# A change to a kernel

A Trainium2 kernel in Tile. Each change is traced through the code before it is run; then its result is given, and at the end why.

## The inputs

From the reference program:

~~~python
D_MODEL = 1024
BATCH = 1
SEQ = 512
DEPTH = 2
CHUNK = 64
N_EVEN = (DEPTH + 1) // 2
N_ODD = DEPTH // 2
EPS = 1e-6
POOL_WINDOWS = (2, 4, 8, 16)
POOL_GROUP = D_MODEL // 8
POOL_WIDTH = POOL_GROUP * len(POOL_WINDOWS)
SC_WIDTH = D_MODEL // 2
SC_GROUPS = 8
CONV_WIDTH = 3
AB_IN = POOL_WIDTH + 3 * SC_WIDTH
AB_OUT = POOL_WIDTH + SC_WIDTH
GLA_HEADS = 4
GLA_DK = D_MODEL // 2
GLA_DV = D_MODEL
GLA_HK = GLA_DK // GLA_HEADS
GLA_HV = GLA_DV // GLA_HEADS
GLA_RANK = 16
GLA_TAU = 16.0
GLA_IN = 2 * GLA_DK + 2 * GLA_DV + GLA_RANK
D_FF = 2816
kernel_name = "hybrid_pool_shortconv_gla_convffn"
_drawn_inputs = setup_inputs
def setup_inputs(seed: int = 0) -> dict:
    key = jax.random.key(seed)
    ks = jax.random.split(key, 24)
    nrm = jax.random.normal
    f = jnp.float32
    return {
        "x": nrm(ks[0], (BATCH, SEQ, D_MODEL), f),
        "mix_norm": 1.0 + 0.02 * nrm(ks[1], (DEPTH, D_MODEL), f),
        "ffn_norm": 1.0 + 0.02 * nrm(ks[2], (DEPTH, D_MODEL), f),
        "ab_w_in": nrm(ks[3], (N_EVEN, D_MODEL, AB_IN), f) * D_MODEL ** -0.5,
        "pool_w": nrm(ks[4], (N_EVEN, len(POOL_WINDOWS), POOL_GROUP, POOL_GROUP), f) * POOL_GROUP ** -0.5,
        "pool_b": 0.02 * nrm(ks[5], (N_EVEN, POOL_WIDTH), f),
        "pool_scale": 1.0 + 0.02 * nrm(ks[6], (N_EVEN, POOL_WIDTH), f),
        "sc_conv_w": nrm(ks[7], (N_EVEN, CONV_WIDTH, SC_WIDTH), f) * CONV_WIDTH ** -0.5,
        "sc_conv_b": 0.02 * nrm(ks[8], (N_EVEN, SC_WIDTH), f),
        "ab_w_out": nrm(ks[9], (N_EVEN, AB_OUT, D_MODEL), f) * AB_OUT ** -0.5,
        "gla_w_in": nrm(ks[10], (N_ODD, D_MODEL, GLA_IN), f) * D_MODEL ** -0.5,
        "gla_w_g2": nrm(ks[11], (N_ODD, GLA_RANK, GLA_DK), f) * GLA_RANK ** -0.5,
        "gla_b_g": 0.1 * nrm(ks[12], (N_ODD, GLA_DK), f),
        "gla_norm": 1.0 + 0.02 * nrm(ks[13], (N_ODD, GLA_HV), f),
        "gla_w_out": nrm(ks[14], (N_ODD, GLA_DV, D_MODEL), f) * GLA_DV ** -0.5,
        "ffn_w_up": nrm(ks[15], (DEPTH, D_MODEL, 2 * D_FF), f) * D_MODEL ** -0.5,
        "ffn_conv_w": nrm(ks[16], (DEPTH, CONV_WIDTH, D_FF), f) * CONV_WIDTH ** -0.5,
        "ffn_conv_b": 0.02 * nrm(ks[17], (DEPTH, D_FF), f),
        "ffn_w_down": nrm(ks[18], (DEPTH, D_FF, D_MODEL), f) * D_FF ** -0.5,
        "final_norm": 1.0 + 0.02 * nrm(ks[19], (D_MODEL,), f),
    }
def setup_inputs(seed=0):
    import zlib
    import numpy as np
    out = dict(_drawn_inputs(seed))
    spreads = {}
    factors = {'ffn_norm': 2.883,
     'pool_b': 3.753,
     'pool_scale': 4.369,
     'sc_conv_b': 4.108,
     'gla_b_g': 3.266,
     'gla_norm': 6.956,
     'ffn_conv_b': 4.32,
     'final_norm': 2.848}
    for name, (base, spread) in spreads.items():
        noise = np.random.default_rng([zlib.crc32(name.encode()), seed]).standard_normal(out[name].shape)
        drawn = base * np.exp(spread * noise) if base else spread * noise
        out[name] = __import__('jax').numpy.asarray(drawn.astype(out[name].dtype))
    for name, factor in factors.items():
        out[name] = (out[name] * factor).astype(out[name].dtype)
    return out
~~~

## The kernel

This version passes the check below. Parts that the changes do not touch are left out, as marked.

~~~python
from contextlib import ExitStack
import concourse.bass as bass
import concourse.tile as tile
from concourse import mybir
from concourse._compat import with_exitstack
F32 = mybir.dt.float32
F32R = mybir.dt.float32r
I32 = mybir.dt.int32
RSQRT_BITS = float(0x5F3759DF)
AF = mybir.ActivationFunctionType
ALU = mybir.AluOpType
P = 128
T = 512
D = 1024
KD = D // P
DFF = 2816
NF = DFF // P
WINDOWS = (2, 4, 8, 16)
CHUNK = 64
NCH = T // CHUNK
NTT = T // P
HEADS = 4
EPS = 1e-6
VG = 1040
RANK = 16
STACK = 96
VG_COLS = (272, 256, 256, 256)
VG_K = ((3, 3, 2), (4, 4), (4, 4), (4, 4))
WBLK = 1024
WPITCH = WBLK + 64
SKEW = 19
VG_SKEW = 48
NBIG = 41
NSIDE = 8
AHEAD = 1
H = T // 2
HK = KD // 2
QUARTER = HK * P
TILE_ORDER = (0, 4, 1, 5, 2, 6, 3, 7)
UNIT = 1.364
MM = 0.2272
PAIR = 7 * UNIT
PLAIN = 8 * UNIT
NORM = 0.46
PE_AT = {"p1": 0, "p2": 1, "p6": 3, "p5": 5, "p7": 6, "p4": 9, "p3": 11}
LEFT = {
    "p1": ("a1", 0), "p2": ("a1", 1), "p6": ("s2", 0), "p5": ("s31p", 1), "p7": ("s31p", 0), "p4": ("a2", 1),
    "p3": ("a2", 0),
}
DOWN_SEVEN = ("p1", "p2", "p6", "p5", "p7", "p3", "p4")
PE_AT_FIRST = {"p1": 0, "p2": 1, "p3": 2, "p6": 3, "p5": 4, "p7": 7, "p4": 9}
PE_AT_LAST = {"p1": 0, "p2": 1, "p6": 3, "p5": 5, "p7": 6, "p3": 7, "p4": 8}
NPLAIN = NF - KD
DOWN_K = (7, 7)
DOWN_AT = (0, 7)
NDOWN = 6
COLS = {}
_n = 0
for _name, _w in (
    ("mix0", 8), ("mix1", 8), ("ffn0", 8), ("ffn1", 8), ("fin", 8),
    ("pool_b", 4), ("pool_scale", 4), ("sc_w", 12), ("sc_b", 4),
    ("b_g", 4), ("gnorm", 2),
    ("fw0", 66), ("fw1", 66), ("fb0", 22), ("fb1", 22),
):
    COLS[_name] = _n
# ... lines 66 to 72 stand in the diff
    big = ctx.enter_context(tc.tile_pool(name="big", bufs=NBIG))
    wp = ctx.enter_context(tc.tile_pool(name="wp", bufs=3))
    wsp = ctx.enter_context(tc.tile_pool(name="wsp", bufs=4))
    hp = ctx.enter_context(tc.tile_pool(name="hp", bufs=2))
    sp = ctx.enter_context(tc.tile_pool(name="sp", bufs=2))
    ps = ctx.enter_context(tc.tile_pool(name="ps", bufs=8, space=bass.MemoryType.PSUM))
    def slot(dt=F32, name="s"):
        return big.tile([P, T], dt, tag="s", name=name)
    stage = {}
    def open_stage(name, bufs=NSIDE):
        if "stack" in stage:
            stage["stack"].close()
        stage["stack"] = ctx.enter_context(ExitStack())
        stage[name] = stage["stack"].enter_context(tc.tile_pool(name=name, bufs=bufs))
    def side(dt=F32, name="s"):
        return stage["side"].tile([P, T], dt, tag="s", name=name)
    open_stage("side")
    def half(name):
        return hp.tile([P, H], F32, tag="h", name=name)
    def bank(name="ps"):
        return ps.tile([P, T], F32, tag="ps", name=name)
    xall = cp.tile([P, KD * T], F32, tag="x", name="xall")
    x3 = xall.rearrange("p (k t) -> p k t", k=KD)
    x = [xall[:, k * T : (k + 1) * T] for k in range(KD)]
    xh = [cp.tile([P, T], F32R, tag=f"xh{k}", name=f"xh{k}") for k in range(KD)]
    xl = [cp.tile([P, T], F32R, tag=f"xl{k}", name=f"xl{k}") for k in range(KD)]
    colt = cp.tile([P, NCOLS], F32, tag="cols", name="colt")
    def col(name, i=0):
        c = COLS[name] + i
        return colt[:, c : c + 1]
    gains = cp.tile([P, KD], F32, tag="gains", name="gains")
    lead = []
    def lead_load(k0, k1):
        raw = wp.tile([P, WBLK], F32, tag="raw", name="raw_lead")[:, : (k1 - k0) * T]
        for c in (slice(0, 2 * P), slice(2 * P, T)) if k0 == 0 else (slice(0, (k1 - k0) * T),):
            nc.sync.dma_start(raw[:, c], w_lead[:, k0 * T + c.start : k0 * T + c.stop])
        lead.append((raw, k0, k1))
    def x_load(k):
        nc.sync.dma_start(x[k], xT[k * P : (k + 1) * P, :])
    nc.scalar.dma_start(gains, gain0)
    x_load(0)
    lead_load(0, 1)
    lead_load(1, 2)
    x_load(1)
    x_load(2)
    lead_load(2, 4)
    x_load(3)
    x_load(4)
    lead_load(4, 6)
    x_load(5)
    x_load(6)
    lead_load(6, 8)
    x_load(7)
    nc.sync.dma_start(colt, cols)
    cp.tile([P, 32], F32, tag="gap", name="gap")
    ones = cp.tile([P, P], F32, tag="ones", name="ones")
    V.memset(ones, 1.0)
    ones_r = cp.tile([P, P], F32R, tag="ones_r", name="ones_r")
    V.tensor_copy(ones_r, ones)
    warm_in = sp.tile([P, 1], F32, tag="warm", name="warm_in", bufs=1)
    S.activation(warm_in, ones[:, 0:1], AF.Abs_reciprocal_sqrt)
    warm = ps.tile([P, T], F32, tag="ps", name="warm")
    def warm_up(n):
        for i in range(n):
            PE.matmul(warm[:, :P], ones, ones, start=True, stop=True)
    warm_up(8)
    eps_t = cp.tile([P, 1], F32, tag="eps", name="eps_t")
    V.memset(eps_t, EPS)
    half3 = cp.tile([P, 1], F32, tag="half3", name="half3")
    V.memset(half3, 1.5)
    ident = cp.tile([P, P], F32, tag="ident", name="ident")
    G.memset(ident, 1.0)
    G.affine_select(ident, ident, [[-1, P]], ALU.is_equal, 0.0, base=0, channel_multiplier=1)
    inv = cp.tile([P, 16], F32, tag="inv", name="inv")
    for t in range(16):
        G.memset(inv[:, t : t + 1], 1.0 / (t + 1))
    def f32(ap):
        return ap.bitcast(F32)
    def split(hi, lo, src):
        S.activation(hi, src, AF.Copy)
        V.tensor_tensor(lo, src, f32(hi), ALU.subtract)
    def down_blocks():
        yield from ((j, k0, kt) for k0, kt in zip(DOWN_AT, DOWN_K) for j in range(4))
        yield from ((j, k0, kt) for j in range(4, KD) for k0, kt in zip(DOWN_AT, DOWN_K))
    def weight_order():
        for j in range(4):
            for b in (4 + j, 8 + j, j):
                yield w_ab[b], KD, P
        for j in TILE_ORDER:
            yield w_abo[j], KD, P
        for l in range(2):
            for j, k0, kt in down_blocks():
                yield w_dn[l, j, :, k0 * P : (k0 + kt) * P], kt, P, SKEW * (l == 1 and j == KD - 1)
            if l == 0:
                off = 0
                for n, ks in zip(VG_COLS, VG_K):
                    for kt in ks:
                        yield w_vg[:, off : off + kt * n], kt, n, VG_SKEW
                        off += kt * n
                for j in TILE_ORDER:
                    yield w_go[j], KD, P
# ... lines 174 to 178 left out
    def fetch_steps():
        src, kt, n, *skew = next(order)
# ... lines 181 to 183 left out
        raw = wp.tile([P, WBLK], F32, tag="raw", name="raw")[:, :m]
        loads.append(nc.sync.dma_start(raw, src).ins)
        parts = []
        def high():
            parts.append(wsp.tile([P, WPITCH], F32R, tag="hi", name="hi")[:, h0 : h0 + m])
            S.activation(parts[0], raw, AF.Copy)
        def low():
            parts.append(wsp.tile([P, WPITCH], F32R, tag="lo", name="lo")[:, h0 : h0 + m])
            V.tensor_tensor(parts[1], raw, f32(parts[0]), ALU.subtract)
            ready.append([t.rearrange("p (k n) -> p k n", k=kt) for t in parts])
# ... lines 194 to 207 left out
    def after(n, fn):
        pending.append((done[0] + n, fn))
# ... lines 210 to 216 left out
    def accumulate(out, wh, wl, ah, al, first=True, last=True, step=None, cut=0, loose=False):
# ... lines 218 to 222 left out
        for i, (w, a) in enumerate(((wh, ah), (wh, al), (wl, ah))):
            for k in range(n):
                PE.matmul(
                    out, w[:, k, :], a[k], start=first and i == 0 and k == 0, stop=last and i == 2 and k == n - 1,
                    skip_group_check=loose,
# ... lines 228 to 230 left out
    def project(rhs_h, rhs_l, fl, advance=True, cut=0):
        h, l = weights()
        o = bank(fl)
# ... lines 234 to 237 left out
    def pre_split(k, gname):
        done = S.activation(xh[k], x[k], AF.Copy, scale=col(gname, k))
        V.scalar_tensor_tensor(xl[k], x[k], col(gname, k), f32(xh[k]), ALU.mult, ALU.subtract)
        return done.ins
    def square_acc(k, acc, ts=slice(0, T)):
        if k == 0 and ts.start == 0:
            S.activation(acc[:, ts], x[0][:, ts], AF.Square)
            return
        sq = slot(name="sq")
        S.activation(sq[:, ts], x[k][:, ts], AF.Square)
        V.tensor_tensor(acc[:, ts], acc[:, ts], sq[:, ts], ALU.add)
    def rsqrt_small(dst, ssum, n, width, between=None):
        v = sp.tile([P, n], F32, tag=f"v{n}", name="v")
        V.tensor_scalar(v, ssum, 1.0 / width, EPS, ALU.mult, ALU.add)
        y = sp.tile([P, n], F32, tag=f"y{n}", name="y")
        S.activation(y, ssum, AF.Abs_reciprocal_sqrt, bias=eps_t, scale=1.0 / width)
        if between:
            between()
        t = sp.tile([P, n], F32, tag=f"t{n}", name="t")
        V.tensor_tensor(t, y, v, ALU.mult)
        V.scalar_tensor_tensor(t, t, -0.5, y, ALU.mult, ALU.mult)
        V.scalar_tensor_tensor(dst, t, 1.5, y, ALU.add, ALU.mult)
    def norm_wide(acc, width, name="rs"):
# ... lines 261 to 263 left out
        def totals():
            b.append(bank("ss"))
            PE.matmul(b[0], ones_r, ah, start=True, stop=False)
            PE.matmul(b[0], ones_r, al, start=False, stop=True)
        return rs, (
            lambda: S.activation(ah, acc, AF.Copy),
            lambda: V.tensor_tensor(al, acc, f32(ah), ALU.subtract),
            totals,
            lambda: S.activation(y, b[0], AF.Abs_reciprocal_sqrt, bias=eps_t, scale=1.0 / width),
            lambda: S.activation(t, y, AF.Square),
            lambda: V.scalar_tensor_tensor(t, b[0], width * EPS, t, ALU.add, ALU.mult),
            lambda: S.activation(t, t, AF.Identity, bias=half3, scale=-0.5 / width),
            lambda: V.tensor_tensor(rs, t, y, ALU.mult),
        )
    def spread_small(y, n):
        b = bank("bc")[:, : n * P]
        for c in range(n):
            PE.matmul(
                b[:, c * P : (c + 1) * P], y[:, c : c + 1].broadcast_to([P, P]), ident, start=True, stop=True
            )
        return b
    def sums(acc, c0=0, n=NTT):
        b = bank("ss")
        for c in range(n):
            PE.matmul(b[:, c : c + 1], acc[:, (c0 + c) * P : (c0 + c + 1) * P], ones[:, 0:1], start=True, stop=True)
        return b
    def norm_rows(acc, first, second):
        y4 = sp.tile([P, NTT], F32, tag="y4", name="y4")
        rs = slot(name="rs")
        after(first, lambda: rsqrt_small(y4, sums(acc)[:, :NTT], NTT, D))
        after(second, lambda: S.activation(rs, spread_small(y4, NTT), AF.Copy))
        return y4, rs
    def conv_steps(u, wname, bname, j, nj):
        acc = []
        def tap(i):
            if i == 0:
                acc.append(slot(name="cacc"))
                S.activation(acc[0], u, AF.Identity, bias=col(bname, j), scale=col(wname, 2 * nj + j))
            else:
                a = acc[0][:, i:]
                V.scalar_tensor_tensor(a, u[:, : T - i], col(wname, (2 - i) * nj + j), a, ALU.mult, ALU.add)
# ... lines 305 to 313 left out
    lo_t, hi_t = slice(0, H), slice(H, T)
    k1, k2 = range(HK), range(HK, KD)
    def mix_parts(i, gname, minus_gain):
        m = {}
        def scale():
            m["x"] = slot(name="xg")
            S.activation(m["x"], x[i], AF.Copy, scale=col(gname, i))
# ... lines 321 to 326 left out
        def sums():
# ... lines 328 to 330 left out
            gain, minus = col(gname, i + HK), minus_gain[:, i : i + 1]
# ... lines 332 to 334 left out
        def high():
            m["h"] = {}
            for n in (1, 0):
                m["h"][n] = slot(F32R, "th")
                S.activation(m["h"][n], m["t"][n], AF.Copy)
# ... lines 340 to 346 left out
        return scale, first_sum, sums, high, low
    def operands(mixed):
        def of_x(ks, ts):
            return [xh[k][:, ts] for k in ks], [xl[k][:, ts] for k in ks]
        def of_mix(n, ts):
            return [mixed[i][n][0][:, ts] for i in k1], [mixed[i][n][1][:, ts] for i in k1]
# ... lines 353 to 358 left out
    def at(t, fn):
        events.append((t, len(events), fn))
    planned = (mybir.EngineType.PE, mybir.EngineType.DVE, mybir.EngineType.Activation)
    tail = {}
    def run_plan():
        steps = sorted(events, key=lambda e: e[:2])
        events.clear()
        with tc.manual_schedule(engines=set(planned)):
            for n, (_, _, fn) in enumerate(steps):
# ... lines 368 to 380 left out
    def seven_weights(src, base, pool, sums, behind=False, lead=None, later=0.0, begin=(26.0, 20.0, 15.4, 9.7), early=0.0):
        w = {}
        def load_sum():
            s31 = w["s31"] = stage[pool].tile([P, WBLK], F32, tag="sum", name="s31", bufs=sums)
            part = src[:, None, D : D + QUARTER].broadcast_to([P, 2, QUARTER])
            nc.sync.dma_start(s31.rearrange("p (a n) -> p a n", a=2), part)
        def add_sum():
            part = src.rearrange("p (a n) -> p a n", a=4)[:, 0:4:3, :]
            G.dma_start(w["s31"].rearrange("p (a n) -> p a n", a=2), part, accum_op=ALU.add)
        def load_left():
            w["raw", 0] = wp.tile([P, WBLK], F32, tag="raw", name="raw")
            nc.sync.dma_start(w["raw", 0], src[:, :D])
        def load_right():
            w["raw", 1] = wp.tile([P, WBLK], F32, tag="raw", name="raw")
            nc.sync.dma_start(w["raw", 1][:, QUARTER:], src[:, D + QUARTER :])
        def tiles(kind, wide):
            if wide:
                return wsp.tile([P, WPITCH], F32R, tag=kind, name=kind)[:, SKEW : SKEW + WBLK]
            tag, bufs = "s" + kind[0], 2 if pool == "up" else 1
            return stage[pool].tile([P, T + 64], F32R, tag=tag, name=tag, bufs=bufs)[:, SKEW : SKEW + T]
        def high(name, src, wide=True):
            h = tiles("hi", wide)
            S.activation(h, src(), AF.Copy)
            w[name] = (h, src)
        def low(name, wide=True):
            h, src = w[name]
            lo = tiles("lo", wide)
            V.tensor_tensor(lo, src(), f32(h), ALU.subtract)
# ... lines 409 to 416 left out
            V.tensor_tensor(s2, w["raw", 0][:, QUARTER:], s2, ALU.subtract)
# ... lines 418 to 428 left out
        if pool == "up":
            when = (*when[:7], *((2.2, 1.5, 4.4) if lead is not None else (0.4, 1.5, 3.3)))
        if pool == "gla":
            when = (-6.75, -4.35, -2.1, -1.6, -0.9, -0.2, 0.5, 4.4, 1.5, 5.3)
        if lead is not None and lead < 2:
# ... lines 434 to 436 left out
        for n, (t, step) in enumerate(zip(when, steps)):
            at(base + t + ((0, 0, 1.2, 1.2, 0.6, 0.6)[lead or 0] if 3 <= n <= 6 else later if n == 0 else 0.0) - (early if n < 7 else 0.0), step)
        return w
    def seven_product(w, b, ops, name, out, first, ts, only=None, low_last=False):
        if out not in b:
            b[out] = bank("st" + out)
        piece, side = LEFT[name]
        ks = [slice(side * QUARTER + k * P, side * QUARTER + (k + 1) * P) for k in range(HK)]
        h, lo = w[piece]
        ah, al = ops[name]()
        for i in range(3) if only is None else (only,):
            wt, a = ((h, ah), (lo, ah), (h, al))[i] if low_last else ((h, ah), (h, al), (lo, ah))[i]
            for k in range(HK):
                PE.matmul(
                    b[out][:, ts], wt[:, ks[k]], a[k],
                    start=first and i == 0 and k == 0, stop=i == 2 and k == HK - 1,
                    skip_group_check=True,
                )
    def negated(gname, t):
        minus = sp.tile([P, HK], F32, tag="mg", name="minus_gain", bufs=1)
        at(t, lambda: V.tensor_scalar(minus, colt[:, COLS[gname] + HK : COLS[gname] + KD], -1.0, None, ALU.mult))
        return minus
    def mix_out(name, gname, acc, lead, fetched):
# ... lines 460 to 464 left out
        def part(n, ks, first, last):
            if first:
                o[n] = (bank(name), *ready.pop(0))
            out, h, lo = o[n]
            accumulate(out, h[:, ks, :], lo[:, ks, :], y_h[ks], y_l[ks], first, last, loose=True)
        for ks, first in ((slice(0, 6), True), (slice(6, KD), False)):
            for n in range(lead):
                at(t, lambda n=n, ks=ks, first=first: part(n, ks, first, not first))
                t += 3 * (ks.stop - ks.start) * MM
                ends[n] = t
        for n in range(lead, KD):
            at(t, lambda n=n: part(n, slice(0, KD), True, True))
# ... lines 477 to 482 left out
        sq = {}
        def outputs(n, j, e):
            def low():
                V.scalar_tensor_tensor(xl[j], x[j], col(gname, j), f32(xh[j]), ALU.mult, ALU.subtract)
            def square():
                sq[n] = acc if n == 0 else slot(name="sq")
                S.activation(sq[n], x[j], AF.Square)
                if 0 < n < KD - 1 and n != 2:
                    G.dma_start(acc if n % 2 else sq[2], sq[n], accum_op=ALU.add)
            def add_square():
                V.tensor_tensor(acc, acc, sq[2], ALU.add)
                V.tensor_tensor(acc, acc, sq[n], ALU.add)
            at(e + 0.1, lambda: V.tensor_tensor(x[j], o[n][0], x[j], ALU.add))
            at(e + 0.9, lambda: S.activation(xh[j], x[j], AF.Copy, scale=col(gname, j)))
# ... lines 497 to 512 left out
        for n, j in enumerate(TILE_ORDER):
            outputs(n, j, ends[n])
        return mixed
    def ffn(l, acc, mixed, finish, ahead, halves_last=False):
        rs, norm = norm_wide(acc, D)
# ... lines 518 to 531 left out
        def seven(j, base):
            b, q = {}, {}
            w = seven_weights(w_up[l, j], base, "up", 3, j <= 3, j if j < 6 else None, 0.8 if j in (6, 7) else 0.0)
# ... lines 535 to 538 left out
            def keep(dst):
                S.activation(dst, b["x"][:, :H], AF.Copy)
# ... lines 541 to 543 left out
            def keep_p7():
                q["k3"] = half("k3")
# ... lines 546 to 551 left out
            for name, out, first, ts in (
                ("p1", "x", True, lo_t), ("p2", "yz", True, lo_t), ("p6", "x", False, lo_t), ("p5", "yz", False, hi_t),
                ("p7", "x", False, lo_t), ("p4", "x", False, lo_t), ("p3", "yz", False, hi_t),
            ):
# ... lines 556 to 560 left out
                for i in range(3) if j == 0 and name in ("p2", "p3") else (None,):
                    wait = 1.5 * UNIT if (name, i) == ("p2", 2) else (i or 0) * UNIT / 3
                    at(t + wait, lambda a=(name, out, first, ts, i, j == 0 and name in ("p2", "p3")): product(*a))
# ... lines 564 to 568 left out
            after = base + PAIR + (NORM + 1.6 if j == 0 else NORM + 0.5 if j == 1 else 0.0)
            at(after + 4.1, lambda: S.activation(q["u"][:, lo_t], b["x"][:, :H], AF.Copy, scale=-1.0))
            at(after + 4.5, u_scaled)
            conv_at(j, after, q)
            at(after + 10.4, lambda: V.tensor_tensor(q["k"], b["yz"], q["k"], ALU.add))
            if apart:
                hi_k = lambda: q["k"][:, hi_t]
                at(after + 10.5, lambda: V.tensor_tensor(hi_k(), b["w"][:, hi_t], hi_k(), ALU.add))
            at(after + 12.3, lambda: V.tensor_tensor(q["a"], q["k"], q["a"], ALU.mult))
        mh, ml = [], []
        def split_m():
            j = len(mh)
            pool = stage["dn"] if j < NDOWN // 2 else big
            mh.append(pool.tile([P, T], F32R, tag="s", name="mh"))
            ml.append(pool.tile([P, T], F32R, tag="s", name="ml"))
# ... lines 584 to 617 left out
        for t, part in zip((5.9, 6.3, 7.99 * UNIT, 11.5, 12.0, 12.7, 13.4, 14.1), norm):
            at(t, part)
        def gelu_table():
            ready_in = sp.tile([P, 1], F32, tag="warm", name="warm", bufs=1)
            S.activation(ready_in, f32(ones_r)[:, 0:1], AF.Gelu)
# ... lines 623 to 635 left out
        def down(j, k0, kt):
            h, lo = ready.pop(0)
            first = j not in o
            if j not in o:
                o[j] = bank("dn")
            accumulate(o[j], h, lo, mh[k0 : k0 + kt], ml[k0 : k0 + kt], first, k0 + kt == NPLAIN, loose=True)
        def down_half(half, k0, kt):
            if half == 0:
                late[k0] = ready.pop(0)
            h, lo = late[k0]
            ts = slice(half * H, half * H + H)
            if k0 == 0:
                o["half"] = bank("dn")
            accumulate(
                o["half"][:, :H], h, lo,
                [m[:, ts] for m in mh[k0 : k0 + kt]], [m[:, ts] for m in ml[k0 : k0 + kt]],
                k0 == 0, k0 + kt == NPLAIN, step=tick,
            )
        def down_seven(p, base):
            w = seven_weights(w_ds[l, p], base, "dn", 2)
            b, q = {}, {}
            def product(name):
# ... lines 658 to 661 left out
                out, first, ts = {
# ... lines 663 to 666 left out
                seven_product(w, b, ops, name, out, first, ts)
            def keep(tile, ts):
                if tile not in q:
                    q[tile] = slot(name=tile)
                S.activation(q[tile][:, ts], b["x"][:, lo_t], AF.Copy)
            def add_p5(tile):
                V.tensor_tensor(q[tile][:, hi_t], b["z"][:, lo_t], q[tile][:, hi_t], ALU.add)
            for n, name in enumerate(DOWN_SEVEN):
# ... lines 675 to 682 left out
        def add_x(j, out, ts=slice(0, T)):
            V.tensor_tensor(out, out, rs[:, ts], ALU.mult)
            V.tensor_tensor(x[j][:, ts], out, x[j][:, ts], ALU.add)
# ... lines 686 to 735 left out
        if halves_last:
            at(t, lambda: add_x(KD - 1, o["half"][:, :H], lo_t))
# ... lines 738 to 741 left out
            at(t, lambda: add_x(KD - 1, o["half"][:, :H], hi_t))
# ... lines 743 to 748 left out
    acc = slot(name="acc")
    pus = [bank("pu") for g in range(4)]
    parts = {}
    def lead_split(n):
        raw, k0, k1 = lead[n]
        hi = wsp.tile([P, WPITCH], F32R, tag="hi", name="hi_lead")[:, : (k1 - k0) * T]
        lo = wsp.tile([P, WPITCH], F32R, tag="lo", name="lo_lead")[:, : (k1 - k0) * T]
        if n == 0:
            for c in (slice(0, 2 * P), slice(2 * P, T)):
                V.tensor_copy(hi[:, c], raw[:, c])
            for c in (slice(0, 2 * P), slice(2 * P, T)):
# ... lines 760 to 762 left out
        for k in range(k0, k1):
            parts[k] = [t[:, (k - k0) * T : (k - k0 + 1) * T] for t in (hi, lo)]
    def lead_x(k):
        S.activation(xh[k], x[k], AF.Copy, scale=gains[:, k : k + 1])
        V.scalar_tensor_tensor(xl[k], x[k], gains[:, k : k + 1], f32(xh[k]), ALU.mult, ALU.subtract)
    def lead_products(k):
        for i, (w, a) in enumerate(((0, xh), (1, xh), (0, xl))):
            for g in range(4):
                PE.matmul(
# ... lines 772 to 774 left out
    with tc.manual_schedule(engines=set(planned)):
# ... lines 776 to 793 left out
        rs, norm = norm_wide(acc, D)
# ... lines 795 to 797 left out
        first_pc = bank("pc")
# ... lines 799 to 806 left out
    def pool_front(g, win, pu):
# ... lines 808 to 810 left out
        while sh < win:
            nxt = slot(name="pt")
            S.activation(nxt[:, :sh], cur[:, :sh], AF.Copy)
            V.tensor_tensor(nxt[:, sh:], cur[:, sh:], cur[:, : T - sh], ALU.add)
# ... lines 815 to 822 left out
        after(3 + 2 * g, lambda: pool_back(g, ph, pl))
    def pool_back(g, ph, pl):
        o = bank("po")
        PE.matmul(o, pw_h[:, g, :], ph, start=True, stop=False)
        PE.matmul(o, pw_h[:, g, :], pl, start=False, stop=False)
        PE.matmul(o, pw_l[:, g, :], ph, start=False, stop=True)
        ya = slot(name="ya")
        V.tensor_scalar(ya, o, col("pool_b", g), col("pool_scale", g), ALU.add, ALU.mult)
        split(y_h[g], y_l[g], ya)
    pw_raw = wp.tile([P, WBLK], F32, tag="raw", name="raw_pw")[:, : 4 * P]
    pw_h, pw_l = side(F32R, "pwh"), side(F32R, "pwl")
    nc.sync.dma_start(pw_raw, w_pool)
# ... lines 835 to 837 left out
    for g, win in enumerate(WINDOWS):
# ... lines 839 to 850 left out
    acc = slot(name="acc")
# ... lines 852 to 854 left out
    def down_out(j):
        if not total:
            total.append(slot(name="acc"))
# ... lines 858 to 861 left out
    acc = total[0]
# ... lines 863 to 875 left out
    def v_tile(c):
        return slot(name="vt") if c == NTT - 1 else stage["gla"].tile([P, T], F32, tag="v", name="vt", bufs=NSIDE - 2)
    vtok = [[v_tile(c) for _ in range(2)] for c in range(NTT)]
    gl = [sp.tile([P, STACK], F32, tag="gl", name="gl", bufs=4) for _ in range(NTT)]
    for c in range(NTT):
        G.memset(gl[c], 0.0)
    def vcols(c, a, n):
        return vtok[c][a // T][:, a % T : a % T + n]
    y4 = sp.tile([P, NTT], F32, tag="y4", name="y4")
    y4n = sp.tile([P, NTT], F32, tag="y4", name="y4n")
    rs = slot(name="rs")
    g2_raw = slot(name="g2")[:STACK, :]
    nc.sync.dma_start(g2_raw, w_g2)
# ... lines 889 to 893 left out
    def g2_split():
        S.activation(g2, g2_raw, AF.Copy)
        V.tensor_tensor(g2[64:STACK, :], g2_raw[64:STACK, :], f32(g2[64:STACK, :]), ALU.subtract)
    def low_rank():
        gb = bank("glT")
        for c in range(NTT):
            PE.transpose(gb[:STACK, c * P : (c + 1) * P], gl[c], ident)
        S.activation(glT, gb[:STACK, :], AF.Copy)
        V.tensor_tensor(glT[32:64, :], gb[32:64, :], f32(glT[32:64, :]), ALU.subtract)
    def gate_logits(h):
        zb = bank("z")
        PE.matmul(zb, g2[:, h * P : (h + 1) * P], glT, start=True, stop=True)
        heads[h]["z"] = slot(name="z")
        V.tensor_scalar(heads[h]["z"], zb, col("b_g", h), None, ALU.add)
# ... lines 908 to 910 left out
    def log_gate(h):
        e = heads[h]["e"]
        S.activation(e, e, AF.Exp, scale=-1.0)
    def log_gate2(h):
        e = heads[h]["e"]
        S.activation(e, e, AF.Ln, bias=1.0)
# ... lines 917 to 921 left out
    def decays(h):
# ... lines 923 to 925 left out
        V.tensor_tensor(
            ek.rearrange("p (a c) -> p a c", a=NCH),
            b3[:, :, CHUNK - 1 : CHUNK].broadcast_to([P, NCH, CHUNK]),
# ... lines 929 to 931 left out
    def decays2(h):
        enb = heads[h]["enb"] = slot(name="enb")
        S.activation(enb, heads[h]["bc"], AF.Exp, scale=-1.0 / 16.0)
    def decays3(h):
        bc, ek = heads[h].pop("bc"), heads[h]["ek"]
        S.activation(bc, bc, AF.Exp, scale=1.0 / 16.0)
        S.activation(ek, ek, AF.Exp, scale=1.0 / 16.0)
        heads[h]["eb"] = bc
    v_banks = {}
    def v_chunk(b, n, k0, kt):
        if k0 == 0:
            v_banks[b] = [bank(f"vg{c}") for c in range(NTT)]
        o = v_banks[b]
        h, lo = ready.pop(0)
        for c in range(NTT):
            cs = slice(c * P, (c + 1) * P)
            for k in range(kt):
                kk = k0 + k
                PE.matmul(o[c][:, :n], xh[kk][:, cs], h[:, k, :], start=kk == 0, stop=False)
                PE.matmul(o[c][:, :n], xl[kk][:, cs], h[:, k, :], start=False, stop=False)
                PE.matmul(o[c][:, :n], xh[kk][:, cs], lo[:, k, :], start=False, stop=kk == KD - 1)
    def v_out(b, n, c):
        o = v_banks[b][c]
        S.activation(vcols(c, b * 256, 256), o[:, :256], AF.Copy, scale=y4n[:, c : c + 1])
        if n > 256:
            V.tensor_scalar(
                gl[c].rearrange("p (a r) -> p a r", a=3)[:, :, :RANK],
                o[:, None, 256:n].broadcast_to([P, 3, RANK]),
# ... lines 960 to 976 left out
    def keys2(h):
        q = heads[h]
        V.tensor_tensor(pairs(q["kb"], 0), pairs(q["ka"], 0), last_decay(q, 1).broadcast_to(wide), ALU.mult)
        q2 = q["q2"] = slot(name="q2")
        S.activation(pairs(q2, 0), pairs(q["q"], 0), AF.Copy)
        V.tensor_tensor(pairs(q2, 1), pairs(q["q"], 1), last_decay(q, 0).broadcast_to(wide), ALU.mult)
        dec = q["dec"] = sp.tile([P, NTT], F32, tag="dec", name="dec", bufs=4)
        V.tensor_tensor(dec[:, :, None], last_decay(q, 0), last_decay(q, 1), ALU.mult)
    def scores(h):
        q = heads[h]
        ab = q["ab"] = bank("att")
        for p in range(NTT):
            both = slice(p * P, (p + 1) * P)
            PE.matmul(ab[:, both], q["k"][:, both], q["q"][:, both], start=True, stop=True)
        for p in range(NTT):
            both = slice(p * P, (p + 1) * P)
            od = slice(p * P + CHUNK, (p + 1) * P)
            PE.matmul(ab[:, od], q["ka"][:, both], q["q"][:, od], start=True, stop=True)
        tb = q["tb"] = bank("kot")
        for p in range(NTT - 1):
            cs = slice(p * P, (p + 1) * P)
            PE.transpose(tb[:, cs], q["kb"][:, cs], ident)
# ... lines 999 to 1002 left out
    def key_rows(h):
        q = heads[h]
        q["kt"] = slot(name="kt")
        S.activation(q["kt"][:, : T - P], q.pop("tb")[:, : T - P], AF.Copy)
    def kv(h):
        q = heads[h]
        kvb = [bank("kv") for _ in range(2)]
        q["kv"] = [kvb[p // 2][:, (p % 2) * 256 : (p % 2) * 256 + 256] for p in range(NTT - 1)]
        for p in range(NTT - 1):
            PE.matmul(
                q["kv"][p], q["kt"][:, p * P : (p + 1) * P], vcols(p, h * 256, 256), start=True, stop=True
            )
    def states(h):
        q = heads[h]
        two = [slot(name="st") for _ in range(2)]
        st = q["st"] = [None] + [two[p // 2][:, (p % 2) * 256 : (p % 2) * 256 + 256] for p in range(NTT - 1)]
        S.activation(st[1], q["kv"][0], AF.Copy)
        for p in (1, 2):
            V.scalar_tensor_tensor(st[p + 1], st[p], q["dec"][:, p : p + 1], q["kv"][p], ALU.mult, ALU.add)
    def outputs(h):
        q = heads[h]
        att = att_t[h % 2]
        two = [bank("o") for _ in range(2)]
        q["o"] = [two[p // 2][:, p % 2 * 256 : p % 2 * 256 + 256] for p in range(NTT)]
        for p in range(NTT):
            cs = slice(p * P, (p + 1) * P)
            PE.matmul(q["o"][p], att[:, cs], vcols(p, h * 256, 256), start=True, stop=p == 0)
            if p:
                PE.matmul(q["o"][p], q["q2"][:, cs], q["st"][p], start=False, stop=True)
    def out_norm(h, t, root=2.2):
        q = heads[h]
        small = {}
        def squares():
            two = [slot(name="ot") for _ in range(2)]
            q["ot"] = [two[p // 2][:, p % 2 * 256 : p % 2 * 256 + 256] for p in range(NTT)]
            small["s"] = sp.tile([P, NTT], F32, tag="os", name="os")
            for p in range(NTT):
                S.activation(
                    q["ot"][p], q["o"][p], AF.Square, scale=y4[:, p : p + 1], accum_out=small["s"][:, p : p + 1]
                )
        def mean():
            small["v"] = sp.tile([P, NTT], F32, tag="v4", name="v")
            V.tensor_scalar(small["v"], small["s"], 1.0 / 256, EPS, ALU.mult, ALU.add)
        def factor():
            r = sp.tile([P, NTT], F32, tag="t4", name="t")
            y = sp.tile([P, NTT], F32, tag="oy", name="oy")
            f = q["f"] = sp.tile([P, NTT], F32, tag="of", name="of")
# ... lines 1050 to 1055 left out
        def scale():
            for p in range(NTT):
                S.activation(q["ot"][p], q["o"][p], AF.Copy, scale=q["f"][:, p : p + 1])
        at(t, squares)
        at(t + root, mean)
        at(t + root + 0.2, factor)
        at(t + root + 2.2, scale)
    def rows(h):
        q = heads[h]
        q["yt"] = [bank("yt") for _ in range(2)]
        for e in range(2):
            for p in range(NTT):
                PE.transpose(q["yt"][e][:, p * P : (p + 1) * P], q["ot"][p][:, e * P : (e + 1) * P], ident)
    def out_gate(h, e, t, split):
        i = 2 * h + e
        def gate():
            V.scalar_tensor_tensor(sil[i], heads[h]["yt"][e], col("gnorm", e), sil[i], ALU.mult, ALU.mult)
        def high():
            y_h[i] = slot(F32R, "yh")
            S.activation(y_h[i], sil[i], AF.Copy)
# ... lines 1076 to 1081 left out
    def mix_in_plan(i, t):
        scale, _, sums, high, low = mix_parts(i, "mix1", minus_gain)
        def done():
            mixed[i] = low()
        at(t, scale)
# ... lines 1087 to 1103 left out
    for b, (n, ks) in enumerate(zip(VG_COLS, VG_K)):
        k0 = 0
        for i, kt in enumerate(ks):
# ... lines 1107 to 1110 left out
            if b == 0 and i == 1:
                then(0.9, lambda: rsqrt_small(y4, sums(acc)[:, :NTT], NTT, D))
                at(t + 2.0, lambda: V.scalar_tensor_tensor(y4n, y4, -1.0, y4, ALU.mult, ALU.mult))
            if b == 0 and i == 2:
                then(0.9, lambda: S.activation(rs, spread_small(y4, NTT), AF.Copy))
# ... lines 1116 to 1128 left out
    def settle(b, out):
        b[out] = bank("st" + out)
        PE.matmul(b[out][:, : P // 2], ones, ones[:, : P // 2], start=True, stop=True, skip_group_check=True)
    def pair(src, kind, h, between=None, early=0.0, begin=(26.0, 20.0, 15.4, 9.7), calm=None):
        nonlocal t
        w = seven_weights(src[h], t, "gla", 2, begin=[b + (early if i > 1 else 0.0) for i, b in enumerate(begin)], early=early)
# ... lines 1135 to 1137 left out
        def product(name):
            if not pair_ops:
                pair_ops.update(operands(mixed))
            out, first, ts = {
# ... lines 1142 to 1145 left out
            seven_product(w, b, pair_ops, name, out, first, ts)
        def keep(tile, ts):
            if tile not in q:
                q[tile] = slot(name=tile)
            S.activation(q[tile][:, ts], b["x"][:, lo_t], AF.Copy)
# ... lines 1151 to 1165 left out
        for n, name in enumerate(DOWN_SEVEN):
            for step in (between or {}).get(n, ()):
                step()
            if calm == n:
                then(0.22, lambda n=n: settle(b, ("x", "yz")[n]))
            then(UNIT, lambda name=name: product(name))
            ends_at.append(t)
        at(ends_at[0] + 0.1, lambda: keep(left, lo_t))
        at(ends_at[2] + 0.1, lambda: keep(left, hi_t))
        at(ends_at[3] + 0.2, lambda: add_p5(left))
        at(ends_at[4] + 0.1, lambda: keep(right, hi_t))
        at(ends_at[4] + 0.6, lambda: add_p5(right))
        at(t - 0.6, left_sum)
        at(t + 0.1, lambda: keep(right, lo_t))
        if kind == "qk":
            at(t + 0.1, right_done)
        else:
            late = 1.5 if h == 2 else 0.15
            at(t + late, left_scaled)
            at(t + late + 0.65, right_scaled)
            soon = (1.6, 1.6, 2.5, 1.0)[h]
            at(t + soon, lambda: silu(0, left))
            at(t + soon + 0.7, lambda: silu(1, right))
    def head_keys(h, d=0.0):
        at(t + d, lambda: keys(h))
        at(t + d + 2.4, lambda: keys2(h))
    def head_scores(h):
        then(2.1, lambda: scores(h))
        at(t + 0.1, lambda: key_rows(h))
        at(t + 0.1, lambda: masked(h))
    def head_kv(h):
        then(1.3, lambda: kv(h))
        at(t + 0.1, lambda: states(h))
    def head_out(h, root=2.2):
        then(3.0, lambda: outputs(h))
        out_norm(h, t + 0.1, root)
    def head_rows(h):
        then(0.9, lambda: rows(h))
    def gates_of(h, t):
        at(t + 2.0, lambda: decays(h))
        at(t + 1.6, lambda: decays2(h))
        at(t + 5.8, lambda: decays3(h))
    def head_gates(h, d, split):
        for e in range(2):
            out_gate(h, e, t + d + 0.75 * e, split)
    gates_of(0, t - 4.0)
    pair(w_qk, "qk", 0, calm=0)
    head_keys(0, 0.2)
    gates_of(1, t - 4.0)
    at(t + 4.0, lambda: log_gate3(3))
    pair(w_qk, "qk", 1)
    head_keys(1, 0.2)
    gates_of(2, t - 3.0)
    head_scores(0)
    pair(w_qk, "qk", 2, {3: (lambda: head_kv(0),)}, 1.6, (17.5, 12.5, 13.5, 9.0))
    head_keys(2, 0.2)
    gates_of(3, t - 5.0)
    head_out(0, 4.5)
    head_scores(1)
    pair(w_qk, "qk", 3, {3: (lambda: head_kv(1),)}, 4.6)
    head_keys(3, 0.2)
    head_out(1)
    head_scores(2)
    pair(w_r, "r", 0, {3: (lambda: head_kv(2),)}, 4.6)
    head_out(2)
    head_scores(3)
    pair(w_r, "r", 1, {3: (lambda: head_rows(0), lambda: head_kv(3))}, 4.6)
    head_gates(0, -1.0, 1.5)
    head_rows(1)
    head_out(3, 2.6)
    pair(w_r, "r", 2, early=3.4)
    head_gates(1, 4.5, 1.5)
    pair(w_r, "r", 3, {1: (lambda: head_rows(2),), 5: (lambda: head_rows(3),)}, 1.2, (20.0, 14.5, 13.0, 9.0), 1)
    head_gates(2, -5.0, 1.5)
    head_gates(3, 3.0, 1.5)
    for i in range(2):
        block(t - 9.5 + 2.5 * i, t - 6.0 + 3.5 * i, t - 4.8 + 4.0 * i)
    run_plan()
    acc = slot(name="acc")
    open_stage("up")
    ready_in = sp.tile([P, 1], F32, tag="warm", name="warm", bufs=1)
# ... lines 1247 to 1300 stand in the diff
    return w.reshape(k, P, b, n).transpose(2, 1, 0, 3).reshape(b, P, k * n)
def kernel(**inputs):
    import numpy as np
    import concourse.bacc as _bacc
    from concourse.bass_utils import run_bass_kernel_spmd as _run
    a = {k: np.asarray(v) for k, v in inputs.items()}
    def chunks(v):
        return v.reshape(-1, P).T
    cols = np.concatenate(
        [chunks(a["mix_norm"][0]), chunks(a["mix_norm"][1]), chunks(a["ffn_norm"][0]), chunks(a["ffn_norm"][1]),
         chunks(a["final_norm"]), chunks(a["pool_b"][0]), chunks(a["pool_scale"][0]),
         chunks(a["sc_conv_w"][0]), chunks(a["sc_conv_b"][0]), chunks(a["gla_b_g"][0]), chunks(a["gla_norm"][0]),
         chunks(a["ffn_conv_w"][0]), chunks(a["ffn_conv_w"][1]), chunks(a["ffn_conv_b"][0]), chunks(a["ffn_conv_b"][1])],
        axis=1,
    )
    gw = a["gla_w_in"][0]
    vg = np.concatenate([gw[:, 1024:1280], gw[:, 3072:3088], gw[:, 1280:2048]], axis=1).reshape(KD, P, VG)
    parts, c0 = [], 0
    for n, ks in zip(VG_COLS, VG_K):
        k0 = 0
        for kt in ks:
            parts.append(vg[k0 : k0 + kt, :, c0 : c0 + n].transpose(1, 0, 2).reshape(P, kt * n))
            k0 += kt
        c0 += n
    g2 = np.zeros((STACK, T), a["gla_w_g2"].dtype)
    for i in range(3):
        g2[32 * i : 32 * i + RANK] = a["gla_w_g2"][0]
    up = []
    for l in range(2):
        b = _blocks(a["ffn_w_up"][l], P)
        up.append(np.concatenate([b[NF:], b[:NF]], axis=2))
    host = {
        "xT": a["x"][0].T,
        "cols": cols,
        "gain0": chunks(a["mix_norm"][0]),
        "w_lead": a["ab_w_in"][0][:, : 4 * P].reshape(KD, P, 4 * P).transpose(1, 0, 2).reshape(P, KD * 4 * P),
        "w_ab": _blocks(a["ab_w_in"][0][:, 4 * P :], P),
        "w_pool": a["pool_w"][0].transpose(1, 0, 2).reshape(P, 4 * P),
        "w_abo": _blocks(a["ab_w_out"][0], P),
        "w_vg": np.concatenate(parts, axis=1),
        "w_qk": np.concatenate([_blocks(gw[:, :512], P), _blocks(gw[:, 512:1024], P)], axis=2),
        "w_r": _blocks(gw[:, 2048:3072], P).reshape(HEADS, 2, P, D).transpose(0, 2, 1, 3).reshape(HEADS, P, 2 * D),
        "w_g2": g2,
        "w_go": _blocks(a["gla_w_out"][0], P),
        "w_up": np.stack(up),
        "w_dn": np.stack([_blocks(a["ffn_w_down"][l][: NPLAIN * P], P) for l in range(2)]),
        "w_ds": np.stack([
            _blocks(a["ffn_w_down"][l][NPLAIN * P :], P).reshape(KD // 2, 2, P, D).transpose(0, 2, 1, 3).reshape(KD // 2, P, 2 * D)
            for l in range(2)
        ]),
    }
    nc = _bacc.Bacc("TRN2", target_bir_lowering=False, num_devices=1)
    arrays, args = {}, []
    for name, v in host.items():
        v = np.ascontiguousarray(v)
        arrays[f"in_{name}"] = v
        args.append(nc.dram_tensor(f"in_{name}", v.shape, mybir.dt.from_np(v.dtype), kind="ExternalInput").ap())
    for i, (shape, dtype) in enumerate(_OUTS):
        dt = mybir.dt.from_np(np.dtype(dtype))
        args.append(nc.dram_tensor(f"out_{i}", shape, dt, kind="ExternalOutput").ap())
    with tile.TileContext(nc) as tc:
# ... lines 1362 to 1365 stand in the diff
~~~

## The check

Each version is built for the chip and then run in the instruction-level simulator with its race detector on. The run must end, and the outputs must be finite and agree with the reference within bounds. A version can fail by a data race, a semaphore race, a deadlock, NaN or inf, wrong values, a read of memory that it has not written, or a refusal by the build. The simulator fills memory that was never written with NaN and refuses most reads of bytes that still belong to an earlier tile. Tile gives a tile its slot at its first write; tiles of one tag take their slots in the order in which the code first writes them, while other ready work may be reordered; a deadlock over slots is found when the kernel is built. The race detector takes semaphore waits and drains, with what follows from them, as order. Queue order serves between TensorE's matmuls and transposes, except in the row-tile case below; on another engine it does not order a compute instruction's write after an earlier compute instruction's read, whatever the distance. It also counts as data races, when nothing orders them, two engines on one PSUM bank and 32-partition quadrant, reads included; two matmuls from different row tiles of one tiling mode into one bank and quadrant; and two Pool instructions in which different Q7 cores both read or both write the same 16 partitions, the cores being counted from each operand's start partition. A wait on an engine's compute instruction covers its earlier compute instructions. Most reads of SBUF or PSUM bytes last written under another tensor's name are refused, padding included.

## Change 1, to the kernel above

~~~diff
--- before.py
+++ after.py
@@ -66,7 +66,7 @@
     _n += _w
 NCOLS = _n
 @with_exitstack
-def trunk_kernel(ctx, tc, xT, cols, gain0, w_lead, w_ab, w_pool, w_abo, w_vg, w_qk, w_r, w_g2, w_go, w_up, w_dn, w_ds, outT):
+def trunk_kernel(ctx, tc, xT, cols, gain0, w_lead, w_ab, w_pool, w_abo, w_vg, w_qk, w_r, w_g2, w_go, w_up, w_dn, w_ds, out):
     nc = tc.nc
     V, S, G, PE = nc.vector, nc.scalar, nc.gpsimd, nc.tensor
     cp = ctx.enter_context(tc.tile_pool(name="cp", bufs=1))
@@ -1247,54 +1247,77 @@
     tc.keep_in_program_order(S.activation(ready_in, ones[:, 0:1], AF.Abs_reciprocal_sqrt))
     mixed = mix_out("go", "ffn1", acc, 2, 2)
     squares = []
+    first_out = out[0]
+    second_out = out[1].rearrange("(t a) b -> t (a b)", a=KD // 2)
+    tokens = []
     def last(j, half=None):
         if not squares:
             squares.append(slot(name="acc"))
         acc = squares[0]
-        ts = slice(0, T) if half is None else slice(half * 256, half * 256 + 256)
         if half is None:
             square_acc(j, acc)
-            if j < KD - 2:
-                S.activation(x[j], x[j], AF.Copy, scale=col("fin", j))
+            S.activation(x[j], x[j], AF.Copy, scale=col("fin", j))
+            if j == KD - 2:
+                S.activation(ready_in, ones[:, 0:1], AF.Abs_reciprocal_sqrt)
             return
+        ts = slice(half * 256, half * 256 + 256)
         sq = slot(name="sq")[:, :256]
         S.activation(sq, x[j][:, ts], AF.Square)
         y2 = sp.tile([P, 2], F32, tag="y2", name="y2")
-        def one(between=None):
-            b = bank("ss")
-            for i, t in enumerate((acc[:, ts], sq)):
-                for c in range(2):
-                    PE.matmul(
-                        b[:, c : c + 1], t[:, c * P : (c + 1) * P], ones[:, 0:1],
-                        start=i == 0 and c == 0, stop=i == 1, skip_group_check=True,
-                    )
-            rsqrt_small(y2, b[:, :2], 2, D, between)
-        def two():
-            return ts, spread_small(y2, 2)
-        if half:
-            scale_out(*spread[0], (0, 2))
-            one(lambda: scale_out(*spread[0], (4,)))
-            scale_out(*spread[0], (6,))
-            scale_out(*two(), range(0, KD, 2))
-        else:
-            after(2, one)
-            after(4, lambda: spread.append(two()))
-    spread = []
-    def scale_out(ts, b, ks):
+        b = []
+        def part(i, t):
+            if not b:
+                b.append(bank("ss"))
+            for c in range(2):
+                PE.matmul(
+                    b[0][:, c : c + 1], t[:, c * P : (c + 1) * P], ones[:, 0:1],
+                    start=i == 0 and c == 0, stop=i == 1, skip_group_check=True,
+                )
+        def root():
+            rsqrt_small(y2, b[0][:, :2], 2, D)
+        if half == 0:
+            S.activation(x[j][:, ts], x[j][:, ts], AF.Copy, scale=col("fin", j))
+            def both():
+                part(0, acc[:, ts])
+                part(1, sq)
+                root()
+            def spread():
+                tokens.append(spread_small(y2, 2))
+                scale_first((0, 2, 4))
+            after(2, both)
+            after(4, spread)
+            return
+        xf = slot(name="xf")[:, :256]
+        V.tensor_scalar(xf, x[j][:, ts], col("fin", j), None, ALU.mult)
+        scale_first((6,))
+        to = [[bank("to") for e in range(2)] for c in range(2)]
+        def turn(k):
+            for c in range(2):
+                at = ts.start + c * P
+                src = xf[:, c * P : (c + 1) * P] if k == j else x[k][:, at : at + P]
+                PE.transpose(to[c][k // 4][:, k % 4 * P : k % 4 * P + P], src, ident)
+        for k in range(5):
+            turn(k)
+        part(0, acc[:, ts])
+        part(1, sq)
+        for k in range(5, KD):
+            turn(k)
+        root()
+        for c in range(2):
+            res = [slot(name="res") for e in range(2)]
+            S.activation(res[0], to[c][0], AF.Copy, scale=y2[:, c : c + 1])
+            V.tensor_scalar(res[1], to[c][1], y2[:, c : c + 1], None, ALU.mult)
+            for e in range(2):
+                queue = nc.scalar if c and e else nc.sync
+                queue.dma_start(second_out[c * P : (c + 1) * P, e * T : (e + 1) * T], res[e])
+    def scale_first(ks):
+        ts, b = slice(0, 256), tokens[0]
         for k in ks:
             o3 = x3[:, k : k + 2, ts]
-            if k < KD - 2:
-                V.tensor_tensor(o3, o3, b[:, None, :].broadcast_to([P, 2, 256]), ALU.mult)
-            else:
-                for i in range(2):
-                    V.scalar_tensor_tensor(
-                        x[k + i][:, ts], x[k + i][:, ts], col("fin", k + i), b, ALU.mult, ALU.mult
-                    )
-            (nc.scalar if k % 4 and ts.start else nc.sync).dma_start(
-                outT[k * P : (k + 2) * P, ts].rearrange("(a p) t -> p a t", p=P), o3
-            )
+            V.tensor_tensor(o3, o3, b[:, None, :256].broadcast_to([P, 2, 256]), ALU.mult)
+            nc.sync.dma_start(first_out[k * P : (k + 2) * P, :].rearrange("(a p) t -> p a t", p=P), o3)
     ffn(1, acc, mixed, last, 0, True)
-_OUTS = [((D, T), "float32")]
+_OUTS = [((2, D, T // 2), "float32")]
 def _blocks(w, n):
     k = w.shape[0] // P
     b = w.shape[1] // n
@@ -1362,4 +1385,4 @@
         trunk_kernel(tc, *args)
     r = _run(nc, [arrays], core_ids=[0])
     o = r.results[0]["out_0"]
-    return np.ascontiguousarray(o.T)[None]
+    return np.concatenate([o[0].T, o[1].reshape(T // 2, D)])[None]
~~~

### Trace

1. The diff, in order.
- Signature: `outT` becomes `out`.
- New views `first_out = out[0]` and `second_out`, and a list `tokens`.
- `last`, full tiles: x[6] is now scaled in place too, and at `j == KD - 2` an activation writes `ready_in` (pool `sp`, tag "warm", bufs=1).
- `last`, halves: one "ss" bank `b`, `part`, `root`. Half 0 scales x[7] and queues `both` and `spread`. Half 1 makes `xf`, four "to" banks, 16 transposes, four `res` slots and four stores.
- `scale_first` replaces `scale_out`.
- `_OUTS` becomes (2, 1024, 256), and the host assembles the result from two halves.

2. Output shapes. `out[0]` is (1024, 256). `out[1].rearrange("(t a) b -> t (a b)", a=4)` has t=256 and a·b=1024, so it is (256, 1024) over contiguous memory. The host uses `o[1].reshape(T // 2, D)`, the same flat order, and `o[0].T` is (256, 1024). Concatenation gives (512, 1024), and `[None]` gives the batch. Each store for k of `first_out` covers rows k·128 to k·128+255 as p, a=2, t=256; `o3` is [128, 2, 256]. The second-half stores have c 0 and 1, e 0 and 1, each [128, 512]: they cover all 256 by 1024 once. Closed by those index expressions.

3. Gains: is each tile scaled by "fin" exactly once? For j from 0 to 6, `square_acc(j, acc)` reads x[j] before `S.activation(x[j], x[j], AF.Copy, scale=col("fin", j))`. For j=7 half 0, `sq` is computed from x[7][:, 0:256] and then that half is scaled. Half 1 puts the scaled values in `xf`, and `turn(7)` takes `xf` through `if k == j`. Columns 256:512 of x[0] to x[6] already carry the gain. `scale_first` for k=0, 2, 4, 6 multiplies columns 0:256 only, so the second half is not multiplied by the first half's factor. The values agree.

4. Transposes. For k=0, c=0: source x[0][:, 256:384], target `to[0][0][:, 0:128]`. For k=5, c=1: `to[1][1][:, 128:256]`. For k=7, c=1: source `xf[:, 128:256]`, target `to[1][1][:, 384:512]`. Each target partition is a token and each column a feature. `y2[:, c : c + 1]` holds the factor of tokens c·128+p, because `part` puts column block c with tokens on the output partitions. The per-partition scale is therefore the right one. All operands are F32, and each output lies in one 2 KiB bank. The start flag's clearing of bits does not harm finished columns: the Trainium skill's PSUM page says that only bits are cleared, never data.

5. The sum group in "ss". `part(0)`: c=0 starts and clears the bank's bits, and c=1 without start overwrites. `part(1)`: both add. Transposes between the parts go to other banks, so they cannot clear these bits. `ts` is bound per call. Closed.

6. Banks in half 1: one "bc" bank held by `tokens`, four "to", one "ss", and perhaps the down half's bank, is seven of eight. `tokens[0]` has its last reader in `scale_first((6,))`, before the transposes. Room exists. ScalarE reads `to[c][0]` and VectorE `to[c][1]`, which are different banks, so the two engines need not meet in one.

7. The small tag "y2": the result tile and the inner `y` of `rsqrt_small` share it with two slots. First writes run inner y, result, inner y, result. The third waits for the first inner y, whose last reader is the half-0 root. The fourth waits for the first result, read by the half-0 spread. Both come earlier, so no cycle.

8. Now the added activation:
`if j == KD - 2: S.activation(ready_in, ones[:, 0:1], AF.Abs_reciprocal_sqrt)`.
Operands are legal, but which tile is `ready_in`? `last` does not bind the name, so it is the variable of `trunk_kernel`, made after `open_stage("up")` as `ready_in = sp.tile([P, 1], F32, tag="warm", name="warm", bufs=1)` and first written just before `mix_out`. The `ready_in` inside `gelu_table` is local to that function and does not rebind this one.

9. Does anything else take the "warm" slot between the two writes? `gelu_table` in `ffn` does:
`ready_in = sp.tile([P, 1], F32, tag="warm", name="warm", bufs=1)` then `S.activation(ready_in, f32(ones_r)[:, 0:1], AF.Gelu)`.
Same pool, same tag, one slot. `ffn(1, ...)` is called after the outer tile's first write. The line that schedules `gelu_table` is left out, but the function is defined per call to bring in the Gelu table for the up products. `finish(6)` follows the down product of tile 6, which needs the gelu results of the up part. So the code order is: outer tile written (A), gelu tile written (B), outer tile written again (C).

10. Slot consequences. B's tile gets the slot at its first write, and only once the outer tile is released. A release depends on all accessors of its tile, and C is now one of them. So B waits for C. Before the change the outer tile had A as its only accessor, and B followed freely.

11. Could C move in front of B? C reads only `ones` and depends otherwise only on A, so a free scheduler might hoist it. But the ffn events run in `run_plan` under `tc.manual_schedule(engines=set(planned))`, and `planned` contains Activation. ScalarE therefore keeps the plan's order. The printed closing lines, `at(t, lambda: add_x(KD - 1, o["half"]...))`, show that the end of the down part is planned too, and tile 6 is finished before it. With B ahead of C in ScalarE order and B waiting for the release after C, neither can proceed. The exact placement of `finish(6)` is among the left-out lines.

12. Remaining places, briefly. `tokens[0]` in half 1 needs the queued `spread` to have run; the removed code relied on `spread[0]` in the same way with the same counts 2 and 4. The `res` and `xf` slots come from the 41-slot pool late, with few live tiles. The store on `nc.scalar` is a plain one.

13. Weighing: data flow, shapes, banks and the new layout hold. The one fault is the stale handle `ready_in`: a one-slot tag whose next owner's first write precedes the old owner's new last access. The forecast is a slot deadlock found while the kernel is built, ahead of any simulation.

Verdict before the run: it deadlocks (chance of passing: 9 in 100).

### Result

The version deadlocked.

~~~text
DeadlockException: Deadlock detected!
Tile s31_7906 (needed by I-7907, InstDMACopy from kernel.py::386) is waiting for a slot of tag 'sum' of pool 'up' (bufs=3); all of that tag's slots are held by s31_7548, s31_7629, s31_7756.
Tile warm_7866 (needed by I-7867, InstActivation from kernel.py::622) is waiting for a slot of tag 'warm' (without tag= or offset=, a tile's tag is its name) of pool 'sp' (bufs=1); all of that tag's slots are held by warm_7245.
Tile raw_7911 (needed by I-7912, InstDMACopy from kernel.py::392) is waiting for a slot of tag 'raw' (without tag= or offset=, a tile's tag is its name) of pool 'wp' (bufs=3); all of that tag's slots are held by raw_7735, raw_7787, raw_7849.
If the tiles on a line above must be live at the same time, raise bufs= for their tag or give some of them another tag.
  line 1384, in kernel: with tile.TileContext(nc) as tc:
~~~

## Trying a fix

Steps 8 to 10 found it: warm_7866, written at I-7867 by `gelu_table`, waits for warm_7245, the outer `ready_in`, in tag 'warm' (bufs=1). The waits of s31_7906 and raw_7911 likely follow. The write in `last` needs a tile of its own.

~~~diff
--- before.py
+++ after.py
@@ -1259,5 +1259,6 @@
             S.activation(x[j], x[j], AF.Copy, scale=col("fin", j))
             if j == KD - 2:
-                S.activation(ready_in, ones[:, 0:1], AF.Abs_reciprocal_sqrt)
+                root_in = sp.tile([P, 1], F32, tag="warm", name="root_in", bufs=1)
+                S.activation(root_in, ones[:, 0:1], AF.Abs_reciprocal_sqrt)
             return
         ts = slice(half * 256, half * 256 + 256)
~~~

The outer tile again ends with its first write, so the Gelu tile can take the slot, and `root_in` follows it after that tile's only access. The tag keeps its size and one slot. What remains is a fault that the build error hid: the four "to" banks beside the half banks, the late slots, or the new output layout. The trace counts seven of eight banks and finds the layout right, so a pass is likely. Chance of passing: 85 in 100.

The patched version passed the check.

The run confirms that `root_in`, a tile of its own, ends the deadlock and that the values agree; the patched version was not run on a chip. The patch cures the fault for the check and gives up nothing of the change. "That tile's only access" holds for the printed lines of `gelu_table`. The pass does not prove the bank count of seven.

## Why change 1 failed

A tile is released only after all its accessors, so a late write through an old handle keeps the slot of a one-slot tag. ScalarE is among the `planned` engines, so a write placed behind the next owner's first write cannot be lifted in front of it.

Before the change, the one printed access of the outer `ready_in` was its first write ahead of `mix_out`. That protected these lines: the slot was free before `gelu_table` needed it.

On a chip. The build stops while the instructions are being ordered, so no program exists and nothing reaches a chip.

The trace in hindsight. Steps 8 to 11 decided it: the name `ready_in`, the single "warm" slot, the later owner in `gelu_table`, and ScalarE's planned order. Step 5 is false in "Transposes between the parts go to other banks": `part(0, acc[:, ts])` and `part(1, sq)` are adjacent, with five `turn` calls before them and three after, so no transpose stands between. Its conclusion holds.

Step 11 rested on left-out lines for where `finish(6)` is placed. The deadlock shows that the late write did not get ahead of the Gelu one. The patched version keeps the layout, bank and `y2` code of steps 2 to 7, and its pass agrees with their conclusions. No second fault appeared.

To carry over. When a late instruction is added that reads or writes an existing tile, look for a later tile of its tag that needs the same slot and is first written in between; with one slot, any later tile of the tag does. Then check whether a fixed engine order or a dependence keeps the late instruction behind that first write; if so, each waits for the other and the build deadlocks.
